# A change to a kernel

A Trainium2 kernel in Tile for eight cores. Each change is traced through the code before it is run; then its result is given, and at the end why.

## The inputs

From the reference program:

~~~python
D_MODEL = 1024
BATCH = 1
SEQ = 512
DEPTH = 1
N_MEM = 256
A_HEADS = 8
A_HEAD_DIM = 64
A_WIDTH = A_HEADS * A_HEAD_DIM
IDX_HEADS = 8
IDX_DIM = 64
TOPK_MAX = 256
Q_BLOCK = 128
CONV_WIDTH = 512
CONV_K = 3
X_HEADS = 4
X_HEAD_DIM = D_MODEL // X_HEADS
D_FF = 2816
ROPE_THETA = 10000.0
EPS = 1e-6
SPLITS = (A_WIDTH, A_HEAD_DIM, A_HEAD_DIM, IDX_HEADS * IDX_DIM, IDX_DIM, IDX_HEADS,
          CONV_WIDTH, CONV_WIDTH, CONV_WIDTH, D_MODEL, D_MODEL)
IN_WIDTH = (A_WIDTH + 2 * A_HEAD_DIM + IDX_HEADS * IDX_DIM + IDX_DIM + IDX_HEADS
            + 3 * CONV_WIDTH + 2 * D_MODEL)
kernel_name = "hybrid_dsa_shortconv_gated_block"
_drawn_inputs = setup_float32
def setup_float32(seed: int = 0) -> dict:
    key = jax.random.key(0)
    ks = iter(jax.random.split(key, 32))
    def w(shape, fan_in):
        return jax.random.normal(next(ks), (DEPTH,) + shape, jnp.float32) * fan_in ** -0.5
    def gain(n):
        return 1.0 + 0.05 * jax.random.normal(next(ks), (DEPTH, n), jnp.float32)
    x = jax.random.normal(next(ks), (BATCH, SEQ, D_MODEL), jnp.float32)
    mem = jax.random.normal(next(ks), (BATCH, N_MEM, D_MODEL), jnp.float32)
    return {
        "x": x,
        "mem": mem,
        "ffn1_pre_g": gain(D_MODEL),
        "ffn1_post_g": gain(D_MODEL),
        "ffn1_w1": w((D_MODEL, D_FF), D_MODEL),
        "ffn1_w3": w((D_MODEL, D_FF), D_MODEL),
        "ffn1_w2": w((D_FF, D_MODEL), D_FF),
        "mix_pre_g": gain(D_MODEL),
        "mix_post_g": gain(D_MODEL),
        "w_in": w((D_MODEL, IN_WIDTH), D_MODEL),
        "conv_w": w((CONV_K, CONV_WIDTH), CONV_K),
        "w_a_out": w((A_WIDTH, D_MODEL), A_WIDTH),
        "w_b_out": w((CONV_WIDTH, D_MODEL), CONV_WIDTH),
        "w_out": w((D_MODEL, D_MODEL), D_MODEL),
        "mem_g": gain(D_MODEL),
        "xattn_pre_g": gain(D_MODEL),
        "xattn_post_g": gain(D_MODEL),
        "xattn_w_q": w((D_MODEL, D_MODEL), D_MODEL),
        "xattn_w_kv": w((D_MODEL, 2 * D_MODEL), D_MODEL),
        "xattn_w_o": w((D_MODEL, D_MODEL), D_MODEL),
        "ffn2_pre_g": gain(D_MODEL),
        "ffn2_post_g": gain(D_MODEL),
        "ffn2_w1": w((D_MODEL, D_FF), D_MODEL),
        "ffn2_w3": w((D_MODEL, D_FF), D_MODEL),
        "ffn2_w2": w((D_FF, D_MODEL), D_FF),
    }
def setup_float32(seed=0):
    import zlib
    import numpy as np
    out = dict(_drawn_inputs(seed))
    spreads = {}
    factors = {'ffn2_pre_g': 3.087, 'ffn2_post_g': 4.123}
    for name, (base, spread) in spreads.items():
        noise = np.random.default_rng([zlib.crc32(name.encode()), seed]).standard_normal(out[name].shape)
        drawn = base * np.exp(spread * noise) if base else spread * noise
        out[name] = __import__('jax').numpy.asarray(drawn.astype(out[name].dtype))
    for name, factor in factors.items():
        out[name] = (out[name] * factor).astype(out[name].dtype)
    return out
def setup_inputs():
    return {k: jnp.asarray(v).astype(jnp.bfloat16) for k, v in setup_float32(0).items()}
~~~

## The kernel

This version passes the check below. Parts that the changes do not touch are left out, as marked.

~~~python
import numpy as np
import ml_dtypes
from concourse import mybir
import concourse.bass as bass
BF = mybir.dt.bfloat16
F32 = mybir.dt.float32
A = mybir.AluOpType
ACTF = mybir.ActivationFunctionType
AX = mybir.AxisListType
P = 128
T = 512
D = 1024
TOK = 64
NDT = 8
FF = 352
EPS = 1e-6
NIT = 5
def input_shard_spec():
    m = ("core_a", "core_b", "hbm")
    return {
        "x": (None, m, None),
        "ffn1_w1": (None, None, m),
        "ffn1_w3": (None, None, m),
        "ffn1_w2": (None, m, None),
        "ffn2_w1": (None, None, m),
        "ffn2_w3": (None, None, m),
        "ffn2_w2": (None, m, None),
    }
# ... lines 29 to 49 left out
def kernel(tc, ins, outs):
    nc = tc.nc
    V, S, G, PE = nc.vector, nc.scalar, nc.gpsimd, nc.tensor
# ... lines 53 to 58 left out
    with tc.sbuf_pool(name="keep", bufs=1) as kp, tc.sbuf_pool(name="work", bufs=2) as wp, tc.psum_pool(name="ps", bufs=7) as pp, tc.psum_pool(name="pw", bufs=1) as pwp, tc.manual_schedule():
        def ps(name):
            t = pp.tile([P, 512], F32, tag="ps", name=name)
            return t
        def load(out, in_):
            nc.sync.dma_start(out=out, in_=in_)
        def pieces(w, src, rows, cols, gates=()):
            n = -(-cols // 712)
            c = -(-cols // n)
            for k in range(rows):
                for row, g in gates:
                    if row == k:
                        S.copy(w[0:1, k, 0:1], g)
                for j in range(0, cols, c):
                    load(w[:, k, j:min(j + c, cols)], src[:, k, j:min(j + c, cols)])
        wps = pwp.tile([P, 512], F32, name="wps")
        def warm(n):
            for _ in range(n):
                PE.matmul(wps[:], lhsT=ident, rhs=cb[:], start=True, stop=True)
        def v3(ap):
            return ap.rearrange("p (k t) -> p k t", t=TOK)
        def fl(t):
            return t[:].rearrange("p k t -> p (k t)")
        def bt(r, n=8):
            return r[:].unsqueeze(1).to_broadcast([P, n, TOK])
        def bg(g, n=8):
            return g.unsqueeze(2).to_broadcast([P, n, TOK])
        def small(nm, n=1, dt=F32):
            return wp.tile([P, n], dt, tag=nm, name=nm)
        B0 = kp.tile([P, 4096], BF, name="B0")
        B1 = kp.tile([P, 4096], BF, name="B1")
        B2 = kp.tile([P, 4096], BF, name="B2")
        def halves(b):
            return [b[:, i * 2048:(i + 1) * 2048].rearrange("p (r f) -> p r f", r=8) for i in range(2)]
        def quarters(b):
            return [b[:, i * 1024:(i + 1) * 1024].rearrange("p (r f) -> p r f", r=8) for i in range(4)]
        u1_r, u2_r = halves(B0), halves(B1)
        rvA, rvB = quarters(B1), quarters(B2)
        mkv_r = B2[:].rearrange("p (r f) -> p r f", r=8)
        kvx_r = kp.tile([P, 8, 192], BF, name="kvx_r")
        rr_r = kp.tile([P, 8, TOK], F32, name="rr_r")
        halo_r = kp.tile([P, 8, 8], BF, name="halo_r")
        gnames = ["mem_g", "ffn1_post_g", "mix_pre_g", "mix_post_g", "xattn_pre_g", "xattn_post_g", "ffn2_pre_g", "ffn2_post_g"]
        xo = kp.tile([TOK, D], BF, name="xo")
        load(xo[:], ins["x"][0])
        cb = kp.tile([P, 512], BF, name="cb")
        load(cb[:], cb_d[:, :])
        ident, dup, swap, ones = (cb[:, i * P:(i + 1) * P] for i in range(4))
        gv1 = kp.tile([8, P], BF, name="gv1")
        load(gv1[:], ins["ffn1_pre_g"][0, :].rearrange("(o p) -> o p", p=P))
        gv = kp.tile([76, P], BF, name="gv")
        def ffn_w13(n):
            w1 = kp.tile([P, NDT, FF], BF, tag="w1", name=n + "w1")
            w3 = kp.tile([P, NDT, FF], BF, tag="w3", name=n + "w3")
            s1 = ins[n + "_w1"][0].rearrange("(o p) f -> p o f", p=P)
            s3 = ins[n + "_w3"][0].rearrange("(o p) f -> p o f", p=P)
            for k in range(0, NDT, 2):
                load(w1[:, k:k + 2, :], s1[:, k:k + 2, :])
                load(w3[:, k:k + 2, :], s3[:, k:k + 2, :])
            return w1, w3
        def ffn_w2(n):
            w2 = kp.tile([P, 3, D], BF, tag="w2", name=n + "w2")
            s2 = ins[n + "_w2"][0]
            pieces(w2, s2[0:256, :].rearrange("(o p) f -> p o f", p=P), 2, D)
            for j in range(2):
                load(w2[0:96, 2, j * 512:(j + 1) * 512], s2[256:352, j * 512:(j + 1) * 512])
            return w2
        f1w13 = ffn_w13("ffn1")
        eps_t = kp.tile([P, 2], F32, name="eps_t")
        V.memset(eps_t[:, 0:1], EPS)
        V.memset(eps_t[:, 1:2], 4 * EPS)
        dm = kp.tile([P, 2], F32, name="dm")
        def preload(func, after):
            S.activation(dm[0:1, 0:1], after, func, scale=0.0)
        preload(ACTF.Sqrt, eps_t[0:1, 0:1])
        with tc.collective(replica_groups=groups, shared_outs=[B0[:], B1[:], B2[:], kvx_r[:], halo_r[:], rr_r[:]], sems=21) as cc:
            sems = list(cc.sems)
            def allgather(dst, src):
                s = sems.pop(0)
                inc = cc.remote_dma_broadcast_einops(dst, src, remote_sem=s, repeat="R p f -> S p R f")
                cc.wait_inc(s, inc, acquire=[dst])
            def alltoall(dst, src):
                s = sems.pop(0)
                inc = cc.remote_dma_broadcast_einops(dst, src, remote_sem=s, rearrange="R p S f -> S p R f")
                cc.wait_inc(s, inc, acquire=[dst])
            g1p = ps("g1p")
            g1T = kp.tile([P, 8], F32, name="g1T")
            u1 = kp.tile([P, 8, TOK], BF, tag="u2", name="u1")
            xT = kp.tile([P, 8, TOK], BF, tag="hb", bufs=2, name="xT")
            xsq = kp.tile([P, 8, TOK], BF, tag="u", name="xsq")
            gT = kp.tile([P, 76], F32, name="gT")
            rr = kp.tile([P, TOK], F32, name="rr")
            def gcol(n):
                i = gnames.index(n)
                return gT[:, i * 8:(i + 1) * 8]
# ... lines 154 to 167 left out
            for k in range(NDT):
                PE.matmul(sxp[:, 0:TOK], lhsT=ones, rhs=xsq[:, k, :], start=(k == 0), stop=(k == NDT - 1))
            S.activation(rr[:], sxp[:, 0:TOK], ACTF.Sqrt, bias=eps_t[:, 0:1], scale=1.0 / D)
            preload(ACTF.Silu, rr[0:1, 0:1])
            V.reciprocal(rr[:], rr[:])
            allgather(rr_r[:], rr[:])
            Sx = kp.tile([P, TOK], F32, tag="hss", bufs=2, name="Sx")
            V.tensor_copy(Sx[:], sxp[:, 0:TOK])
            for i in range(2):
                V.tensor_copy(xT[:, 4 * i:4 * i + 4, :], v3(ups[i][:, 0:256]))
            R_all = rr_r[:].rearrange("p r f -> p (r f)")
            warm(2)
            for i, n in enumerate(gnames):
                S.dma_start(out=gv[i * 8:(i + 1) * 8, :], in_=ins[n][0, :].rearrange("(o p) -> o p", p=P))
            S.dma_start(out=gv[64:76, :], in_=ins["conv_w"][0].rearrange("k (c p) -> (k c) p", p=P))
            def wload(name, lo, hi, rows=8, tag=None, gates=()):
                w = kp.tile([P, rows, hi - lo], BF, tag=tag or f"{name}_{lo}", name=f"{name}_{lo}")
                pieces(w, ins[name][0][:, lo:hi].rearrange("(o p) f -> p o f", p=P), rows, hi - lo, gates)
                return w
            memt = [kp.tile([P, D], BF, tag=f"mem{i}", name=f"mem{i}") for i in range(2)]
            for i in range(2):
# ... lines 189 to 192 left out
            core_t = kp.tile([P, 136], F32, name="core_t")
            load(core_t[:], core_d[bass.ds(pid, 1), :, :].rearrange("o p f -> (o p) f"))
            w_qa = wload("w_in", 0, 512)
            mask_t = kp.tile([P, T], BF, name="mask_t")
            load(mask_t[:], mask_d[bass.ds(pid, 1), :, :].rearrange("o p f -> (o p) f"))
            w_cv = kp.tile([P, 8, 1024], BF, tag="w_in_1736", name="w_in_1736")
# ... lines 199 to 201 left out
            CH = ((0, 2), (2, 2), (4, 2), (6, 1), (7, 1))
            def ffn_a(rhs, w13, nm, mid=None):
                w1, w3 = w13
                acc = {}
                order = [(k, m, wi) for k in range(4) for m in range(3) for wi in range(2)]
                order2 = [(k, m, wi) for m in range(3) for wi in range(2) for k in range(4, 8)]
                hid = []
                def mm(k, m, wi):
                    if k == 0:
                        acc[m, wi] = ps(f"{nm}a{m}{wi}")
                    PE.matmul(acc[m, wi][0:msz[m], :], lhsT=(w1, w3)[wi][:, k, m * P:m * P + msz[m]], rhs=rhs(k), start=(k == 0), stop=(k == NDT - 1))
                for o in order:
                    mm(*o)
                if mid:
                    mid()
                for k, m, wi in order2:
                    mm(k, m, wi)
                    if (k, wi) == (7, 1):
                        sl = wp.tile([P, T], F32, tag="w2k", bufs=4, name=nm + "silu")
                        hb_ = wp.tile([P, T], F32, tag="w2k", bufs=4, name=nm + "hb")
                        h = kp.tile([P, T], BF, tag=f"hid{m}", name=f"{nm}hid{m}")
                        n = msz[m]
                        for q in range(2 if m == 2 else 1):
                            cs = slice(q * 256, q * 256 + 256) if m == 2 else slice(0, 512)
                            V.tensor_tensor(sl[0:n, cs], acc[m, 0][0:n, cs], R_all[0:n, cs], A.mult)
                            S.activation(sl[0:n, cs], sl[0:n, cs], ACTF.Silu)
                        V.tensor_tensor(hb_[0:n, :], acc[m, 1][0:n, :], R_all[0:n, :], A.mult)
                        for q in range(2 if m == 2 else 1):
                            cs = slice(q * 256, q * 256 + 256) if m == 2 else slice(0, 512)
                            V.tensor_tensor(h[0:n, cs], sl[0:n, cs], hb_[0:n, cs], A.mult)
                        hid.append(h)
                preload(ACTF.Sqrt, sl[0:1, 0:1])
                return hid
            f1fs = {}
            fs3 = []
            def rv1(c):
                d0, n = CH[c]
                return B1[:, d0 * 512:(d0 + n) * 512].rearrange("p (r f) -> p r f", r=8)
            def ffn_b(hid, w2, c):
                d0, n = CH[c]
                if c < 3:
                    fs = kp.tile([P, 8, n, TOK], BF, tag=f"fs{c}", name=f"f1fs{c}")[:]
                else:
                    if c == 3:
                        fs3.append(kp.tile([P, 2, 8, 1, TOK], BF, tag="fs3", name="f1fs3"))
# ... lines 247 to 252 left out
                if n == 2:
                    V.tensor_copy(fs[:, :, 0, :], src[0])
                    S.copy(fs[:, :, 1, :], src[1])
                else:
                    V.tensor_copy(fs[:, 0:4, 0, :], src[0][:, 0:4])
                    S.copy(fs[:, 4:8, 0, :], src[0][:, 4:8])
                alltoall(rv1(c), fs.rearrange("p r i t -> p r (i t)"))
                f1fs[c] = fs
            class Norm:
                def __init__(self, nm, g1, scale, eps, hb, Sx, g2):
                    self.nm, self.scale, self.eps, self.hb, self.Sx, self.g2 = nm, scale, eps, hb, Sx, g2
                    self.g1 = gcol(g1)
                    self.parts = []
                    self.tt = kp.tile([P, 8, TOK], BF, tag="tt", bufs=1, name=nm + "tt")
                    if g2:
                        self.tg = kp.tile([P, 8, TOK], BF, tag="tg_", bufs=1, name=nm + "tg")
                        self.st12 = ps(nm + "st12")
                    self.st0 = ps(nm + "st0")
                def chunk(self, c, F):
                    nm, (d0, n) = self.nm, CH[c]
                    sl = slice(d0, d0 + n)
                    sq = wp.tile([P, 2, TOK], BF, tag="sq2", bufs=4, name=nm + "sq")
# ... lines 275 to 277 left out
                    if self.g2:
                        pr = wp.tile([P, 2, 2, TOK], BF, tag="pr", bufs=4, name=nm + "pr")
# ... lines 280 to 283 left out
                def stats(self, c):
                    sq, pr = self.parts[c]
                    n, last = CH[c][1], len(CH) - 1
                    for i in range(n):
                        PE.matmul(self.st0[:, 0:TOK], lhsT=ones, rhs=sq[:, i, :], start=(c == 0 and i == 0), stop=(c == last))
                    if self.g2:
                        for i in range(n):
                            PE.matmul(self.st12[:, 0:2 * TOK], lhsT=ones, rhs=pr[:, i, :, :], start=(c == 0 and i == 0), stop=(c == last))
                def rstd(self):
                    r = kp.tile([P, TOK], F32, tag="rstd", bufs=2, name=self.nm + "r")
                    S.activation(r[:], self.st0[:, 0:TOK], ACTF.Sqrt, bias=eps_t[:, self.eps:self.eps + 1], scale=1.0 / D)
                    V.reciprocal(r[:], r[:])
                    return r
                def finish(self, xg, ready=None):
                    nm = self.nm
                    r = self.rstd()
                    rb = small("nrb", TOK, BF)
                    V.tensor_copy(rb[:], r[:])
                    hg = kp.tile([P, 8, TOK], BF, tag="hg", bufs=1, name=nm + "hg")
                    for i in range(2):
                        sl = slice(4 * i, 4 * i + 4)
                        V.tensor_tensor(hg[:, sl], self.tg[:, sl], bt(rb, 4), A.mult)
                        V.tensor_tensor(hg[:, sl], hg[:, sl], xg[:, sl], A.add)
                        if ready:
                            ready(i, hg)
                    a = small("na", TOK)
                    V.tensor_tensor(a[:], self.st12[:, TOK:2 * TOK], r[:], A.mult)
                    V.scalar_tensor_tensor(a[:], self.st12[:, 0:TOK], 2.0, a[:], A.mult, A.add)
                    V.tensor_tensor(a[:], a[:], r[:], A.mult)
                    hss = kp.tile([P, TOK], F32, tag="hss", bufs=2, name=nm + "hss")
                    V.tensor_tensor(hss[:], a[:], self.Sx[:], A.add)
                    r2 = kp.tile([P, TOK], F32, tag="rstd2", bufs=2, name=nm + "r2")
                    S.activation(r2[:], hss[:], ACTF.Sqrt, bias=eps_t[:, 0:1], scale=1.0 / D)
                    V.reciprocal(r2[:], r2[:])
                    return hg, r2, r, hss
                def residual(self, r, hf):
                    nm = self.nm
                    m = kp.tile([P, 8, TOK], F32, tag="fs0", name=nm + "m")
                    G.tensor_tensor(m[:], self.tt[:], bt(r), A.mult)
                    h = kp.tile([P, 8, TOK], F32, tag="h", bufs=2, name=nm + "h")
                    G.tensor_tensor(h[:], m[:], hf[:], A.add)
                    return h
            def next_in(h, gname, nm):
                hb = kp.tile([P, 8, TOK], BF, tag="hb", bufs=2, name=nm + "hb")
                G.tensor_copy(hb[:], h[:])
                xg = kp.tile([P, 8, TOK], BF, tag="xg", bufs=2, name=nm + "xg")
                G.tensor_tensor(xg[:], h[:], bg(gcol(gname)), A.mult)
                return hb, xg
            xs = {}
            def own_x():
                gvp = ps("gvp")
                PE.matmul(gvp[:, 0:76], lhsT=gv[:, :], rhs=ident[0:76, 0:76], start=True, stop=True)
                V.tensor_copy(gT[:], gvp[:, 0:76])
                xg1 = kp.tile([P, 8, TOK], BF, tag="xg", bufs=2, name="xg1")
                G.tensor_tensor(xg1[:], xT[:], bg(gcol("mix_pre_g")), A.mult)
                xs.update(xg=xg1)
            mss = kp.tile([P, 4], F32, name="mss")
            def mem_stats(i):
                mj = wp.tile([P, D], BF, tag="w2k", bufs=4, name="mj")
                S.activation(mj[:], memt[i][:], ACTF.Square, accum_out=mss[:, i:i + 1])
            hid = ffn_a(lambda k: u1_r[k // 4][:, :, (k % 4) * TOK:(k % 4 + 1) * TOK], f1w13, "f1")
            own_x()
            mdg = kp.tile([P, 2, P], BF, name="mdg")
            KO, IO, VO = 0, 640, 64
            wk5t = kp.tile([P, 5, NDT, 128], BF, tag="wk5", name="wk5t")
# ... lines 349 to 357 left out
            def wk_run(n):
                for _ in range(n):
                    if wk_ops:
                        V.tensor_copy(*wk_ops.pop(0))
            wkvmT = kp.tile([P, 4096], BF, tag="wkvmT", name="wkvmT")
            wkv = wkvmT[:, 0:2048].rearrange("p (a k f) -> p a k f", a=2, k=8)
            mT = wkvmT[:, 2048:4096].rearrange("p (k f) -> p k f", k=8)
            mts = []
            def mem_evac():
                for k2, pt in mts:
                    S.copy(mT[:, k2 * 2:k2 * 2 + 2, :].rearrange("p k f -> p (k f)"), pt[:])
                mts.clear()
            def mem_transpose(k2):
                pt = ps("mpt")
                for k in range(2):
                    for i in range(2):
                        PE.matmul(pt[:, k * 256 + i * P:k * 256 + (i + 1) * P], lhsT=memt[i][:, (k2 * 2 + k) * P:(k2 * 2 + k + 1) * P], rhs=mdg[:, i, :], start=True, stop=True)
                mts.append((k2, pt))
# ... lines 376 to 379 left out
            mem_stats(1)
            S.activation(mss[:, 2:4], mss[:, 0:2], ACTF.Sqrt, bias=eps_t[:, 0:1], scale=1.0 / D)
            wk_run(5)
            ffn_b(hid, f1w2, 2)
            wk_run(3)
            V.reciprocal(mss[:, 2:4], mss[:, 2:4])
            for i in range(2):
                V.tensor_scalar(mdg[:, i, :], ident, mss[:, 2 + i:3 + i], None, A.mult)
            N1 = Norm("n1", "ffn1_post_g", 0.5, 0, xT, Sx, "mix_pre_g")
            reds = {}
            def fc(c):
                d0, n = CH[c]
                red = ps("red")
                rv = rv1(c)
                for s in range(8):
                    PE.matmul(red[:, 0:n * TOK], lhsT=ident, rhs=rv[:, s, :], start=(s == 0), stop=(s == 7))
                N1.chunk(c, red[:, 0:n * TOK])
            ffn_b(hid, f1w2, 3)
            ffn_b(hid, f1w2, 4)
# ... lines 399 to 410 left out
            fc(3)
            N1.stats(2)
            warm(1)
            fc(4)
            N1.stats(3)
            N1.stats(4)
            mem_transpose(0)
            mem_transpose(1)
            mem_transpose(2)
            warm(2)
            hg, r2, r1, hss1 = N1.finish(xs["xg"])
            preload(ACTF.Exp, r2[0:1, 0:1])
            mem_evac()
            mem_transpose(3)
            mem_evac()
            def proj(pt, c0, w, col, m, x):
                for k in range(NDT):
                    PE.matmul(pt[0:m, c0:c0 + TOK], lhsT=w[:, k, col:col + m], rhs=x[:, k, :], start=(k == 0), stop=(k == NDT - 1))
            kp5 = ps("kp5")
            for j in range(5):
                proj(kp5, j * TOK, wk5[j], 0, P, hg)
            cr = kp.tile([P, TOK], F32, name="cr")
            sr = kp.tile([P, TOK], F32, name="sr")
            V.tensor_tensor(cr[:], core_t[:, 0:64], r2[:], A.mult)
            V.tensor_tensor(sr[:], core_t[:, 64:128], r2[:], A.mult)
            kvx = kp.tile([P, 3, TOK], BF, name="kvx")
            ka = wp.tile([P, 2, TOK], F32, tag="ka", bufs=1, name="ka")
            kb = wp.tile([P, 2, TOK], F32, tag="kb", bufs=1, name="kb")
            k5 = kp5[:, 0:320].rearrange("p (j t) -> p j t", t=TOK)
            V.tensor_tensor(ka[:], k5[:, 0:2, :], bt(cr, 2), A.mult)
            V.tensor_tensor(kb[:], k5[:, 2:4, :], bt(sr, 2), A.mult)
            V.tensor_tensor(kvx[:, 0:2, :], ka[:], kb[:], A.add)
            V.tensor_tensor(kvx[:, 2, :], k5[:, 4, :], r2[:], A.mult)
            allgather(kvx_r[:], fl(kvx))
            u = kp.tile([P, 8, TOK], BF, tag="u", name="u")
            G.tensor_tensor(u[:], hg[:], bt(r2), A.mult)
            for i in range(2):
                for k in range(0, 8, 4):
                    load(wkv[:, i, k:k + 4], ins["xattn_w_kv"][0, k * P:(k + 4) * P, bass.ds(pid * P + i * D, P)].rearrange("(o p) f -> p o f", p=P))
            w_g.append(wload("w_in", 3784, 4808))
            for k in range(0, 8, 4):
                G.tensor_tensor(mT[:, k:k + 4], mT[:, k:k + 4], gcol("mem_g")[:, k:k + 4].unsqueeze(2).to_broadcast([P, 4, 256]), A.mult)
            qraw = kp.tile([P, 8, TOK], BF, tag="hid2", name="qraw")
            qT = kp.tile([P, 8, TOK], BF, name="qT")
            qp = ps("qp")
            for t in range(4):
                proj(qp, t * TOK, w_kq, 128 + t * P, P, hg)
            S.copy(qraw[:, 0:4, :], v3(qp[:, 0:256]))
            wip = ps("wip")
            for k in range(NDT):
                PE.matmul(wip[0:TOK, 0:8], lhsT=hg[:, k, :], rhs=w_kq[:, k, 704:712], start=(k == 0), stop=(k == NDT - 1))
            wcol = kp.tile([P, 4], F32, name="wcol")
            for half in range(2):
                V.tensor_copy(wcol[half * 64:(half + 1) * 64, :].rearrange("p (a b) -> p a b", b=2),
                              wip[0:TOK, 0:8].rearrange("p (b h a) -> p h a b", b=2, h=2)[:, half])
            wsel = kp.tile([P, 4, P], BF, name="wsel")
            for j in range(4):
                V.tensor_scalar(wsel[:, j, :], dup, wcol[:, j:j + 1], None, A.mult)
            proj(qp, 4 * TOK, w_qa, 0, P, hg)
            qsp = ps("qsp")
            PE.matmul(qsp[:, 0:256], lhsT=swap, rhs=qraw[:, 0:4, :].rearrange("p k t -> p (k t)"), start=True, stop=True)
            def rope(o):
                q1 = wp.tile([P, 4, TOK], F32, tag="q1", bufs=1, name="q1")
                q2 = wp.tile([P, 4, TOK], F32, tag="q2", bufs=1, name="q2")
                V.tensor_tensor(q1[:], qraw[:, o:o + 4, :], bt(cr, 4), A.mult)
                V.tensor_tensor(q2[:], v3(qsp[:, o * TOK:(o + 4) * TOK]), bt(sr, 4), A.mult)
                V.tensor_tensor(qT[:, o:o + 4, :], q1[:], q2[:], A.add)
            rope(0)
            for t in range(1, 4):
                proj(qp, (4 + t) * TOK, w_qa, t * P, P, hg)
            S.copy(qraw[:, 4:8, :], v3(qp[:, 256:512]))
            JS = ((0, 0), (0, 2), (64, 0), (64, 2))
            sc = ps("sc")
            rps = []
            for j, (b, t0) in enumerate(JS):
                rp = ps("rp")
                PE.matmul(rp[:], lhsT=qT[b:b + 64, t0:t0 + 2, :], rhs=kvx_r[b:b + 64, :, 64:128], start=True, stop=True)
                rps.append(rp)
            for j in range(4):
                rl = wp.tile([P, T], BF, tag="rl", bufs=3, name="rl")
                if j % 2 == 0:
                    S.activation(rl[:], rps[j][:], ACTF.Relu)
                else:
                    V.tensor_scalar(rl[:], rps[j][:], 0.0, None, A.max)
                PE.matmul(sc[:], lhsT=wsel[:, j, :], rhs=rl[:], start=(j == 0), stop=(j == 3))
            fill = []
            def q_proj(pt, c0, w, col, x, nk=NDT):
                for k in range(nk):
                    fill.append(lambda k=k: PE.matmul(pt[:, c0:c0 + TOK], lhsT=w[:, k, col:col + P], rhs=x[:, k, :], start=(k == 0), stop=(k == nk - 1)))
            def run(n):
                for _ in range(min(n, len(fill))):
                    fill.pop(0)()
# ... lines 503 to 506 left out
            sh = kp.tile([P, T], F32, tag="mem1", name="sh")
# ... lines 508 to 513 left out
            cv = kp.tile([P, 8, TOK], F32, tag="mem0", name="cv")
            cj = kp.tile([P, T], BF, tag="mA", name="cj")
            cja = kp.tile([P, T], BF, tag="mg", name="cja")
            off = kp.tile([P, 2], F32, name="off")
# ... lines 518 to 520 left out
            io8 = kp.tile([P, 8], F32, name="io8")
# ... lines 522 to 529 left out
            def ev0():
                S.copy(cv[:], v3(cvp[:]))
                cext = kp.tile([P, 4, TOK + 2], F32, tag="hid1", name="cext")
                G.tensor_tensor(cext[:, :, 2:], cv[:, 0:4, :], cv[:, 4:8, :], A.mult)
                halo_s = kp.tile([P, 4, 2], BF, name="halo_s")
                G.tensor_copy(halo_s[:], cext[:, :, TOK:TOK + 2])
                allgather(halo_r[:], halo_s[:].rearrange("p a b -> p (a b)"))
                hs = wp.tile([P, 8, 8], F32, tag="hsel", bufs=1, name="hsel")
# ... lines 538 to 542 left out
                z = kp.tile([P, 4, TOK], F32, tag="xq", name="z")
                zt = kp.tile([P, 4, TOK], F32, tag="hid0", name="zt")
                def cw(j):
                    return cwv[:, j * 4:(j + 1) * 4].unsqueeze(2).to_broadcast([P, 4, TOK])
# ... lines 547 to 556 left out
            def ev1():
                cvb = kp.tile([P, 4, TOK], F32, tag="mkv_s", name="cvb")
                S.copy(cvb[:], v3(st["cbp"][:, 0:256]))
                yb = kp.tile([P, 4, TOK], BF, tag="yb", name="yb")
                G.tensor_tensor(yb[:], st["z"][:], cvb[:], A.mult)
                st["yb"] = yb
                st["gp"] = []
                for i in range(2):
                    gp = ps("gp")
                    for t in range(8):
                        q_proj(gp, t * TOK, w_g[i], t * P, u)
                    st["gp"].append(gp)
            tg = [kp.tile([P, 8, TOK], BF, name=f"tg{i}") for i in range(2)]
            def gate(i):
                S.activation(tg[i][:], v3(st["gp"][i][:]), ACTF.Tanh, scale=0.5)
# ... lines 572 to 610 left out
            zz = wp.tile([P, T], F32, tag="w2k", bufs=4, name="zz")
# ... lines 612 to 620 left out
            mb = kp.tile([P, T], BF, name="mb")
# ... lines 622 to 628 left out
            vN = kp.tile([P, 4, P], BF, name="vN")
# ... lines 630 to 645 left out
            mB = kp.tile([P, 8, TOK], BF, tag="hid1", name="mB")
            pTp = kp.tile([P, 4, 512], BF, tag="w_in_1224", name="pT")
            pes, sms, dgs = [], [], []
            def soft(j):
                ml = wp.tile([P, T], F32, tag="w2k", bufs=4, name="ml")
                mx = small(f"mx{j}")
                V.tensor_tensor_reduce(ml[:], lps[j][:], mb[:], -0.125, 3e38, A.add, A.min, mx[:])
                pe = wp.tile([P, T], BF, tag="rl", bufs=3, name="pe")
                sm = small(f"sm{j}")
                S.activation(pe[:], ml[:], ACTF.Exp, bias=mx[:], scale=-1.0, accum_out=sm[:])
                pes.append(pe)
                sms.append(sm)
            def norm_t(j):
                V.reciprocal(sms[j][:], sms[j][:])
                dg = wp.tile([P, P], BF, tag="dg", name="dg")
                V.tensor_scalar(dg[:], ident, sms[j][:], None, A.mult)
                tp = ps("tp")
                for t in range(4):
                    PE.matmul(tp[:, t * P:(t + 1) * P], lhsT=pes[j][:, t * P:(t + 1) * P], rhs=dg[:], start=True, stop=True)
                return tp
            op_ = ps("op")
            def evac_t(j, tp):
                dst = pTp[:, :, j * P:(j + 1) * P]
                if j % 2 == 0:
                    V.tensor_copy(dst, tp[:].rearrange("p (a b) -> p a b", b=P))
                else:
                    S.copy(dst, tp[:].rearrange("p (a b) -> p a b", b=P))
            def pv(j):
                for t in range(4):
                    PE.matmul(op_[:, j * P:(j + 1) * P], lhsT=vN[:, t, :], rhs=pTp[:, t, j * P:(j + 1) * P], start=(t == 0), stop=(t == 3))
            soft(0)
            soft(1)
            soft(2)
            t0_ = norm_t(0)
            soft(3)
            t1_ = norm_t(1)
            evac_t(0, t0_)
            t2_ = norm_t(2)
            t3_ = norm_t(3)
            evac_t(1, t1_)
            evac_t(2, t2_)
            evac_t(3, t3_)
            warm(2)
            pv(0)
            pv(1)
            pv(2)
            warm(1)
            pv(3)
            oT = kp.tile([P, 4, TOK], BF, tag="oT", name="oT")
            V.tensor_copy(oT[0:64], v3(op_[0:64, 0:256]))
            S.copy(oT[64:128], v3(op_[64:128, 256:512]))
            warm(2)
            V.scalar_tensor_tensor(fl(mB), fl(tg[1]), 1.0, ybp[:], A.add, A.mult)
            mkv_s = kp.tile([P, 512], BF, name="mkv_s")
            S.copy(mkv_s[:], mkp[:])
            allgather(mkv_r, mkv_s[:])
            preload(ACTF.Sqrt, sms[3][0:1, 0:1])
            mA = kp.tile([P, 8, TOK], BF, tag="mA", name="mA")
            mg = kp.tile([P, 8, TOK], BF, tag="mg", name="mg")
            for i in range(2):
# ... lines 706 to 711 left out
                V.tensor_tensor(mg[:, sl, :], mA[:, sl, :], mB[:, sl, :], A.add)
            def dense(w, rhs, nm, N, nwarm=5):
                for c, (d0, n) in enumerate(CH):
                    pt = ps(nm)
                    for i in range(n):
                        for k in range(NDT):
                            PE.matmul(pt[:, i * TOK:(i + 1) * TOK], lhsT=w[:, k, (d0 + i) * P:(d0 + i + 1) * P], rhs=rhs[:, k, :], start=(k == 0), stop=(k == NDT - 1))
                    N.chunk(c, pt[:, 0:n * TOK])
                    if c:
                        N.stats(c - 1)
                N.stats(len(CH) - 1)
                warm(nwarm)
            N2 = Norm("n2", "mix_post_g", 1.0, 1, hb1, hss1, "xattn_pre_g")
            dense(w_o, mg, "M", N2)
            ug, r4, r3, hss2 = N2.finish(xg2)
            preload(ACTF.Exp, r4[0:1, 0:1])
            h2 = N2.residual(r3, h1)
            hb2, xg3 = next_in(h2, "ffn2_pre_g", "h2")
            xq = kp.tile([P, 8, TOK], BF, tag="xq", name="xq")
            for i in range(2):
                xqp = ps("xqp")
                for t in range(4):
                    for k in range(NDT):
                        PE.matmul(xqp[:, t * TOK:(t + 1) * TOK], lhsT=w_xq[:, k, (4 * i + t) * P:(4 * i + t + 1) * P], rhs=ug[:, k, :], start=(k == 0), stop=(k == NDT - 1))
                V.tensor_tensor(xq[:, 4 * i:4 * i + 4], v3(xqp[:, 0:256]), bt(r4, 4), A.mult)
            xls = []
            for i in range(2):
                xl = ps("xl")
                for hh in range(2):
                    o, h = 64 * hh, 2 * i + hh
                    for e in range(2):
                        PE.matmul(xl[o:o + 64, 0:256], lhsT=xq[:, 2 * h + e, :], rhs=mkv_r[:, 2 * h + e, 0:256], start=(e == 0), stop=(e == 1))
                xls.append(xl)
            warm(4)
            xmx = small("xmx", 2)
            xsm = small("xsm", 2)
            xpe = kp.tile([P, 2, 256], BF, tag="tg0", name="xpe")
            xdg = kp.tile([P, 2, P], BF, name="xdg")
            xpT = kp.tile([P, 4, P], BF, tag="tg1", name="xpT")
            for i in range(2):
                V.tensor_reduce(xmx[:, i:i + 1], xls[i][:, 0:256], AX.X, A.max)
                V.tensor_scalar(xmx[:, i:i + 1], xmx[:, i:i + 1], -0.0625, None, A.mult)
                S.activation(xpe[:, i, :], xls[i][:, 0:256], ACTF.Exp, bias=xmx[:, i:i + 1], scale=0.0625, accum_out=xsm[:, i:i + 1])
            preload(ACTF.Sqrt, xsm[0:1, 1:2])
            for i in range(2):
                V.reciprocal(xsm[:, i:i + 1], xsm[:, i:i + 1])
                V.tensor_scalar(xdg[:, i, :], ident, xsm[:, i:i + 1], None, A.mult)
                xtp = ps("xtp")
                for mt in range(2):
                    PE.matmul(xtp[:, mt * P:(mt + 1) * P], lhsT=xpe[:, i, mt * P:(mt + 1) * P], rhs=xdg[:, i, :], start=True, stop=True)
                V.tensor_copy(xpT[:, 2 * i:2 * i + 2, :], xtp[:, 0:256].rearrange("p (a b) -> p a b", b=P))
            warm(2)
            xoa = kp.tile([P, 8, TOK], BF, tag="mA", name="xoa")
            for i in range(2):
                xop2 = ps("xop2")
                for r in range(4):
                    for mt in range(2):
                        PE.matmul(xop2[:, r * TOK:(r + 1) * TOK], lhsT=mkv_r[:, 4 * i + r, 256 + mt * P:256 + (mt + 1) * P], rhs=xpT[:, 2 * i + mt, (r // 2) * 64:(r // 2) * 64 + 64], start=(mt == 0), stop=(mt == 1))
                if i == 0:
                    V.tensor_copy(xoa[:, 0:4], v3(xop2[:, 0:256]))
                else:
                    S.copy(xoa[:, 4:8], v3(xop2[:, 0:256]))
            warm(1)
            N3 = Norm("n3", "xattn_post_g", 1.0, 0, hb2, hss2, "ffn2_pre_g")
            dense(w_xo, xoa, "C", N3, 12)
            fg, r6, r5, _ = N3.finish(xg3, lambda i, t: allgather(u2_r[i], t[:, i * 4:i * 4 + 4, :].rearrange("p k t -> p (k t)")))
            preload(ACTF.Silu, r6[0:1, 0:1])
            allgather(rr_r[:], r6[:])
            h3 = N3.residual(r5, h2)
            hid = ffn_a(lambda k: u2_r[k // 4][:, :, (k % 4) * TOK:(k % 4 + 1) * TOK], f2w13, "f2")
            g4 = gcol("ffn2_post_g")
            fin_r = halves(B0)
            H = 32
            sts = {}
            parts = {}
            tt4 = kp.tile([P, 2, 8, H], BF, tag="tt", name="tt4")
            h4b = kp.tile([P, 2, 8, H], BF, tag="hg", name="h4b")
            h3v = h3[:].rearrange("p k (a t) -> p a k t", a=2)
            def up_b(a, c, mid=None):
                fs = kp.tile([P, 8, 4, H], BF, tag=f"fs{2 * a + c}", name=f"f2fs{a}{c}")
                def mm(po, dt, m):
                    PE.matmul(po, lhsT=f2w2[0:msz[m], m, dt * P:(dt + 1) * P],
                              rhs=hid[m][0:msz[m], :].rearrange("p (r t) -> p r t", t=TOK)[:, :, a * H:(a + 1) * H], start=(m == 0), stop=(m == 2))
                def evac(i, src):
                    if i % 2 == 0:
                        V.tensor_copy(fs[:, :, i:i + src.shape[2], :], src)
                    else:
                        S.copy(fs[:, :, i:i + src.shape[2], :], src)
# ... lines 800 to 820 left out
            def red_b(a, c):
                red = ps("red")
                for s in range(8):
                    PE.matmul(red[:, 0:P], lhsT=ident, rhs=rvB[2 * a + c][:, s, :], start=(s == 0), stop=(s == 7))
                F = red[:, 0:P].rearrange("p (k t) -> p k t", t=H)
                sq = wp.tile([P, 4, H], BF, tag="sq2", bufs=4, name="n4sq")
                S.activation(sq[:], F, ACTF.Square)
                V.scalar_tensor_tensor(tt4[:, a, 4 * c:4 * c + 4, :], F, 0.5, g4[:, 4 * c:4 * c + 4].unsqueeze(2).to_broadcast([P, 4, H]), A.mult, A.mult)
                parts[a, c] = sq
            def stat_b(a, c):
                if c == 0:
                    sts[a] = ps(f"n4st{a}")
                for i in range(4):
                    PE.matmul(sts[a][:, 0:H], lhsT=ones, rhs=parts[a, c][:, i, :], start=(c == 0 and i == 0), stop=(c == 1 and i == 3))
            def fin_a(a):
                r7 = kp.tile([P, H], F32, tag="rstd", bufs=2, name="r7")
                S.activation(r7[:], sts[a][:, 0:H], ACTF.Sqrt, bias=eps_t[:, 0:1], scale=1.0 / D)
                V.reciprocal(r7[:], r7[:])
                h4t = wp.tile([P, 8, H], F32, tag="q1", bufs=1, name="h4t")
                V.tensor_tensor(h4t[:], tt4[:, a], r7[:].unsqueeze(1).to_broadcast([P, 8, H]), A.mult)
                V.tensor_tensor(h4b[:, a], h4t[:], h3v[:, a], A.add)
            def fin_b(a):
                fp = ps("fp")
                for g in range(4):
                    for i in range(2):
                        PE.matmul(fp[g * H:(g + 1) * H, i * P:(i + 1) * P], lhsT=h4b[:, a, 2 * g + i, :], rhs=ident, start=True, stop=True, tile_position=(0, g * H))
                fin_s = kp.tile([P, 256], BF, tag=("oT", "yb")[a], name="fin_s")
                V.tensor_copy(fin_s[:], fp[:, 0:256])
                allgather(fin_r[a], fin_s[:])
                for g in range(4):
                    nc.sync.dma_start(out=outs[0][0].rearrange("(r t) d -> t r d", t=TOK)[a * H:(a + 1) * H, :, g * 256:(g + 1) * 256], in_=fin_r[a][g * H:(g + 1) * H])
# ... lines 852 to 867 left out
~~~

## The check

Each version is built for the chip and then run in the instruction-level simulator with its race detector on. The run must end, and the outputs must be finite and agree with the reference within bounds. A version can fail by a data race, a semaphore race, a deadlock, NaN or inf, wrong values, a read of memory that it has not written, or a refusal by the build. The simulator fills memory that was never written with NaN and refuses most reads of bytes that still belong to an earlier tile. Tile gives a tile its slot at its first write; tiles of one tag take their slots in the order in which the code first writes them, while other ready work may be reordered; a deadlock over slots is found when the kernel is built.

## Change 1, to the kernel above

~~~diff
--- before.py
+++ after.py
@@ -176,7 +176,7 @@
             for i in range(2):
                 V.tensor_copy(xT[:, 4 * i:4 * i + 4, :], v3(ups[i][:, 0:256]))
             R_all = rr_r[:].rearrange("p r f -> p (r f)")
-            warm(2)
+            warm(4)
             for i, n in enumerate(gnames):
                 S.dma_start(out=gv[i * 8:(i + 1) * 8, :], in_=ins[n][0, :].rearrange("(o p) -> o p", p=P))
             S.dma_start(out=gv[64:76, :], in_=ins["conv_w"][0].rearrange("k (c p) -> (k c) p", p=P))
@@ -218,17 +218,15 @@
                     mm(k, m, wi)
                     if (k, wi) == (7, 1):
                         sl = wp.tile([P, T], F32, tag="w2k", bufs=4, name=nm + "silu")
-                        hb_ = wp.tile([P, T], F32, tag="w2k", bufs=4, name=nm + "hb")
                         h = kp.tile([P, T], BF, tag=f"hid{m}", name=f"{nm}hid{m}")
                         n = msz[m]
                         for q in range(2 if m == 2 else 1):
                             cs = slice(q * 256, q * 256 + 256) if m == 2 else slice(0, 512)
                             V.tensor_tensor(sl[0:n, cs], acc[m, 0][0:n, cs], R_all[0:n, cs], A.mult)
                             S.activation(sl[0:n, cs], sl[0:n, cs], ACTF.Silu)
-                        V.tensor_tensor(hb_[0:n, :], acc[m, 1][0:n, :], R_all[0:n, :], A.mult)
                         for q in range(2 if m == 2 else 1):
                             cs = slice(q * 256, q * 256 + 256) if m == 2 else slice(0, 512)
-                            V.tensor_tensor(h[0:n, cs], sl[0:n, cs], hb_[0:n, cs], A.mult)
+                            V.tensor_tensor(h[0:n, cs], sl[0:n, cs], acc[m, 1][0:n, cs], A.mult)
                         hid.append(h)
                 preload(ACTF.Sqrt, sl[0:1, 0:1])
                 return hid
@@ -258,8 +256,13 @@
                     S.copy(fs[:, 4:8, 0, :], src[0][:, 4:8])
                 alltoall(rv1(c), fs.rearrange("p r i t -> p r (i t)"))
                 f1fs[c] = fs
+            def post_eps(hss, nm):
+                E = kp.tile([P, TOK], F32, tag="E", name=nm)
+                V.tensor_scalar(E[:], hss[:], EPS / D, EPS * EPS, A.mult, A.add)
+                return E
             class Norm:
-                def __init__(self, nm, g1, scale, eps, hb, Sx, g2):
+                def __init__(self, nm, g1, scale, eps, hb, Sx, g2, E=None):
+                    self.E = E
                     self.nm, self.scale, self.eps, self.hb, self.Sx, self.g2 = nm, scale, eps, hb, Sx, g2
                     self.g1 = gcol(g1)
                     self.parts = []
@@ -291,10 +294,14 @@
                             PE.matmul(self.st12[:, 0:2 * TOK], lhsT=ones, rhs=pr[:, i, :, :], start=(c == 0 and i == 0), stop=(c == last))
                 def rstd(self):
                     r = kp.tile([P, TOK], F32, tag="rstd", bufs=2, name=self.nm + "r")
-                    S.activation(r[:], self.st0[:, 0:TOK], ACTF.Sqrt, bias=eps_t[:, self.eps:self.eps + 1], scale=1.0 / D)
+                    if self.E is not None:
+                        V.scalar_tensor_tensor(r[:], self.st0[:, 0:TOK], 1.0 / D, self.E[:], A.mult, A.add)
+                        S.activation(r[:], r[:], ACTF.Sqrt)
+                    else:
+                        S.activation(r[:], self.st0[:, 0:TOK], ACTF.Sqrt, bias=eps_t[:, self.eps:self.eps + 1], scale=1.0 / D)
                     V.reciprocal(r[:], r[:])
                     return r
-                def finish(self, xg, ready=None):
+                def finish(self, xg, ready=None, mid=None):
                     nm = self.nm
                     r = self.rstd()
                     rb = small("nrb", TOK, BF)
@@ -312,6 +319,8 @@
                     V.tensor_tensor(a[:], a[:], r[:], A.mult)
                     hss = kp.tile([P, TOK], F32, tag="hss", bufs=2, name=nm + "hss")
                     V.tensor_tensor(hss[:], a[:], self.Sx[:], A.add)
+                    if mid:
+                        mid()
                     r2 = kp.tile([P, TOK], F32, tag="rstd2", bufs=2, name=nm + "r2")
                     S.activation(r2[:], hss[:], ACTF.Sqrt, bias=eps_t[:, 0:1], scale=1.0 / D)
                     V.reciprocal(r2[:], r2[:])
@@ -385,7 +394,7 @@
             V.reciprocal(mss[:, 2:4], mss[:, 2:4])
             for i in range(2):
                 V.tensor_scalar(mdg[:, i, :], ident, mss[:, 2 + i:3 + i], None, A.mult)
-            N1 = Norm("n1", "ffn1_post_g", 0.5, 0, xT, Sx, "mix_pre_g")
+            N1 = Norm("n1", "ffn1_post_g", 0.5, 0, xT, Sx, "mix_pre_g", post_eps(Sx, "E1"))
             reds = {}
             def fc(c):
                 d0, n = CH[c]
@@ -418,11 +427,9 @@
             mem_transpose(1)
             mem_transpose(2)
             warm(2)
-            hg, r2, r1, hss1 = N1.finish(xs["xg"])
+            hg, r2, r1, hss1 = N1.finish(xs["xg"], None, mem_evac)
             preload(ACTF.Exp, r2[0:1, 0:1])
-            mem_evac()
             mem_transpose(3)
-            mem_evac()
             def proj(pt, c0, w, col, m, x):
                 for k in range(NDT):
                     PE.matmul(pt[0:m, c0:c0 + TOK], lhsT=w[:, k, col:col + m], rhs=x[:, k, :], start=(k == 0), stop=(k == NDT - 1))
@@ -456,6 +463,7 @@
             for t in range(4):
                 proj(qp, t * TOK, w_kq, 128 + t * P, P, hg)
             S.copy(qraw[:, 0:4, :], v3(qp[:, 0:256]))
+            mem_evac()
             wip = ps("wip")
             for k in range(NDT):
                 PE.matmul(wip[0:TOK, 0:8], lhsT=hg[:, k, :], rhs=w_kq[:, k, 704:712], start=(k == 0), stop=(k == NDT - 1))
@@ -466,6 +474,7 @@
             wsel = kp.tile([P, 4, P], BF, name="wsel")
             for j in range(4):
                 V.tensor_scalar(wsel[:, j, :], dup, wcol[:, j:j + 1], None, A.mult)
+            warm(3)
             proj(qp, 4 * TOK, w_qa, 0, P, hg)
             qsp = ps("qsp")
             PE.matmul(qsp[:, 0:256], lhsT=swap, rhs=qraw[:, 0:4, :].rearrange("p k t -> p (k t)"), start=True, stop=True)
@@ -486,6 +495,7 @@
                 rp = ps("rp")
                 PE.matmul(rp[:], lhsT=qT[b:b + 64, t0:t0 + 2, :], rhs=kvx_r[b:b + 64, :, 64:128], start=True, stop=True)
                 rps.append(rp)
+            warm(1)
             for j in range(4):
                 rl = wp.tile([P, T], BF, tag="rl", bufs=3, name="rl")
                 if j % 2 == 0:
@@ -664,32 +674,27 @@
                     PE.matmul(tp[:, t * P:(t + 1) * P], lhsT=pes[j][:, t * P:(t + 1) * P], rhs=dg[:], start=True, stop=True)
                 return tp
             op_ = ps("op")
-            def evac_t(j, tp):
-                dst = pTp[:, :, j * P:(j + 1) * P]
-                if j % 2 == 0:
-                    V.tensor_copy(dst, tp[:].rearrange("p (a b) -> p a b", b=P))
-                else:
-                    S.copy(dst, tp[:].rearrange("p (a b) -> p a b", b=P))
             def pv(j):
                 for t in range(4):
                     PE.matmul(op_[:, j * P:(j + 1) * P], lhsT=vN[:, t, :], rhs=pTp[:, t, j * P:(j + 1) * P], start=(t == 0), stop=(t == 3))
+            def evac(j, eng):
+                (V.tensor_copy if eng is V else S.copy)(pTp[:, :, j * P:(j + 1) * P], tps[j][:].rearrange("p (a b) -> p a b", b=P))
+            tps = []
             soft(0)
             soft(1)
             soft(2)
-            t0_ = norm_t(0)
+            tps.append(norm_t(0))
             soft(3)
-            t1_ = norm_t(1)
-            evac_t(0, t0_)
-            t2_ = norm_t(2)
-            t3_ = norm_t(3)
-            evac_t(1, t1_)
-            evac_t(2, t2_)
-            evac_t(3, t3_)
-            warm(2)
+            tps.append(norm_t(1))
+            tps.append(norm_t(2))
+            evac(0, V)
+            evac(1, S)
             pv(0)
+            tps.append(norm_t(3))
+            evac(2, V)
+            evac(3, S)
             pv(1)
             pv(2)
-            warm(1)
             pv(3)
             oT = kp.tile([P, 4, TOK], BF, tag="oT", name="oT")
             V.tensor_copy(oT[0:64], v3(op_[0:64, 0:256]))
@@ -742,7 +747,7 @@
                     for e in range(2):
                         PE.matmul(xl[o:o + 64, 0:256], lhsT=xq[:, 2 * h + e, :], rhs=mkv_r[:, 2 * h + e, 0:256], start=(e == 0), stop=(e == 1))
                 xls.append(xl)
-            warm(4)
+            warm(6)
             xmx = small("xmx", 2)
             xsm = small("xsm", 2)
             xpe = kp.tile([P, 2, 256], BF, tag="tg0", name="xpe")
@@ -753,14 +758,16 @@
                 V.tensor_scalar(xmx[:, i:i + 1], xmx[:, i:i + 1], -0.0625, None, A.mult)
                 S.activation(xpe[:, i, :], xls[i][:, 0:256], ACTF.Exp, bias=xmx[:, i:i + 1], scale=0.0625, accum_out=xsm[:, i:i + 1])
             preload(ACTF.Sqrt, xsm[0:1, 1:2])
+            xtps = []
             for i in range(2):
                 V.reciprocal(xsm[:, i:i + 1], xsm[:, i:i + 1])
                 V.tensor_scalar(xdg[:, i, :], ident, xsm[:, i:i + 1], None, A.mult)
                 xtp = ps("xtp")
                 for mt in range(2):
                     PE.matmul(xtp[:, mt * P:(mt + 1) * P], lhsT=xpe[:, i, mt * P:(mt + 1) * P], rhs=xdg[:, i, :], start=True, stop=True)
-                V.tensor_copy(xpT[:, 2 * i:2 * i + 2, :], xtp[:, 0:256].rearrange("p (a b) -> p a b", b=P))
-            warm(2)
+                xtps.append(xtp[:, 0:256].rearrange("p (a b) -> p a b", b=P))
+            V.tensor_copy(xpT[:, 0:2, :], xtps[0])
+            S.copy(xpT[:, 2:4, :], xtps[1])
             xoa = kp.tile([P, 8, TOK], BF, tag="mA", name="xoa")
             for i in range(2):
                 xop2 = ps("xop2")
@@ -774,11 +781,12 @@
             warm(1)
             N3 = Norm("n3", "xattn_post_g", 1.0, 0, hb2, hss2, "ffn2_pre_g")
             dense(w_xo, xoa, "C", N3, 12)
-            fg, r6, r5, _ = N3.finish(xg3, lambda i, t: allgather(u2_r[i], t[:, i * 4:i * 4 + 4, :].rearrange("p k t -> p (k t)")))
+            fg, r6, r5, hss3 = N3.finish(xg3, lambda i, t: allgather(u2_r[i], t[:, i * 4:i * 4 + 4, :].rearrange("p k t -> p (k t)")))
             preload(ACTF.Silu, r6[0:1, 0:1])
             allgather(rr_r[:], r6[:])
             h3 = N3.residual(r5, h2)
             hid = ffn_a(lambda k: u2_r[k // 4][:, :, (k % 4) * TOK:(k % 4 + 1) * TOK], f2w13, "f2")
+            E2 = post_eps(hss3, "E2")
             g4 = gcol("ffn2_post_g")
             fin_r = halves(B0)
             H = 32
@@ -834,7 +842,8 @@
                     PE.matmul(sts[a][:, 0:H], lhsT=ones, rhs=parts[a, c][:, i, :], start=(c == 0 and i == 0), stop=(c == 1 and i == 3))
             def fin_a(a):
                 r7 = kp.tile([P, H], F32, tag="rstd", bufs=2, name="r7")
-                S.activation(r7[:], sts[a][:, 0:H], ACTF.Sqrt, bias=eps_t[:, 0:1], scale=1.0 / D)
+                V.scalar_tensor_tensor(r7[:], sts[a][:, 0:H], 1.0 / D, E2[:, a * H:(a + 1) * H], A.mult, A.add)
+                S.activation(r7[:], r7[:], ACTF.Sqrt)
                 V.reciprocal(r7[:], r7[:])
                 h4t = wp.tile([P, 8, H], F32, tag="q1", bufs=1, name="h4t")
                 V.tensor_tensor(h4t[:], tt4[:, a], r7[:].unsqueeze(1).to_broadcast([P, 8, H]), A.mult)
~~~

### Trace

1. Hunks in order.
 - `warm(2)` becomes `warm(4)` after the rr gather; bank `wps`.
 - `ffn_a` drops `hb_` (tag `w2k`) and its R multiply; `h` now multiplies `sl` by PSUM `acc[m, 1]`.
 - New `post_eps` writes a [128,64] F32 tile, tag `E`; `Norm` takes `E`.
 - `rstd` gets a branch using `E`; `finish` gets `mid`, called before r2.
 - `N1` receives `post_eps(Sx, "E1")`.
 - `N1.finish` runs `mem_evac` as `mid`; both `mem_evac()` calls around `mem_transpose(3)` go.
 - One `mem_evac()` is added after `S.copy(qraw[:, 0:4, :], ...)`.
 - `warm(3)` comes before `proj(qp, 4 * TOK, ...)`, `warm(1)` after the `rp` matmuls.
 - The attention `tp` evacuations are reordered through the list `tps`; two warms go.
 - `warm(4)` becomes `warm(6)`; xtp copies come after both transposes, the second on S; a `warm(2)` goes.
 - `hss3` is kept, `E2` is made after the second `ffn_a`, and `fin_a` uses it.

2. Warm calls. Each writes `wps[:]` with `start=True, stop=True` from `ident` and `cb`, both loaded long before. All are PE writes in one bank that nobody else uses, and the PSUM page states that matmuls complete in program order. They only add time.

3. Does dropping R from the second FFN factor keep the value? Before, f = R·f', where R = 1/sqrt(ss/D + EPS). Post-norm gives f/sqrt(mean f² + EPS) = f'/sqrt(mean f'² + EPS/R²). EPS/R² = EPS·ss/D + EPS². `V.tensor_scalar(E[:], hss[:], EPS / D, EPS * EPS, A.mult, A.add)` is exactly that. For N1, ss is `Sx`, a copy of `sxp[:, 0:TOK]`, from which `rr` was made. For the last norm, ss is `hss3`, from which `r6`, the gathered R, was made. In `finish`, `st12[:, 0:TOK]` is scaled by r once and `st12[:, TOK:2*TOK]` by r twice, so the cross and square terms match f' with the new r. The algebra holds. The body of `chunk` is partly left out, so its details are not judged.

4. Are the operands legal? `V.tensor_tensor(h[0:n, cs], sl[0:n, cs], acc[m, 1][0:n, cs], A.mult)` has one PSUM input and SBUF output. `V.scalar_tensor_tensor(r[:], self.st0[:, 0:TOK], 1.0 / D, self.E[:], ...)` also has one PSUM tensor. The PSUM page permits VectorE at most one. For m=2, n=96 and the two `cs` halves cover 512 columns.

5. Slots of `acc`, `E`, `hss`. `acc[m, 1]` is held until Silu ends; six accumulators plus `gvp` make 7 of the 7 `ps` buffers, and V and S wait only on earlier PE work, so no circular wait appears. Tag `E` has one slot: E1 is last read in N1's rstd, E2 is written after the second `ffn_a`. Tag `hss` has two: Sx, n1hss, n2hss (over Sx), n3hss (over n1hss). N2.finish's `self.Sx` read of n1hss precedes n3hss in V's order, and nothing is allocated after n3hss, so E2 reads live data. `E2[:, a * H:(a + 1) * H]` is 0:32 and 32:64, the own tokens in `h3v`'s order.

6. `mem_evac` as `mid`. At that point `mts` holds k2 = 0, 1, 2 from `mem_transpose(0)` to `(2)`. The S copies write `mT[:, 0:2]`, `[2:4]`, `[4:6]`, then `mts.clear()`. After `preload`, `mem_transpose(3)` fills a `pt` bank and appends k2 = 3. No copy of it follows there any more: the `mem_evac()` behind it was removed.

7. Does anything read `mT[:, 6:8]` before the moved `mem_evac()`? Walking the code after `mem_transpose(3)`: `kp5` projections, `kvx`, `allgather(kvx_r[:], ...)`, `u`, loads of `wkv`, `w_g.append(...)`, and then
 `for k in range(0, 8, 4): G.tensor_tensor(mT[:, k:k + 4], mT[:, k:k + 4], gcol("mem_g")[:, k:k + 4]..., A.mult)`.
 Trip k = 0 reads `mT[:, 0:4]`, written by the evacuations of k2 = 0 and 1. Trip k = 4 reads `mT[:, 4:8]`: 4:6 came from k2 = 2, but 6:8 comes only from k2 = 3. The added `mem_evac()` stands after `S.copy(qraw[:, 0:4, :], v3(qp[:, 0:256]))`, and `qraw` is created below this G loop. So the G read is traced before the write.

8. Could another line fill those bytes first? `mT` is `wkvmT[:, 2048:4096]` viewed as 8 blocks of 256, so blocks 6 and 7 are columns 3584 to 4095. The `wkv` loads write 0:2048 only. Every printed write of `mT` is in `mem_evac` or is the G multiply itself. Four lines after `mem_transpose` (376-379) are left out, but in the version before, the k2 = 3 copy was the producer of blocks 6 and 7, and its bank is not produced until `mem_transpose(3)`.
 Could dependency tracking put S ahead of G? Tile derives its edges from access order in the code, so the later S copy becomes a write after G's read and waits for it. The wrong order is enforced, not left to chance.

9. Consequence. G multiplies 512 columns per partition that hold the simulator's NaN fill (or whatever tile last used the slot). Later S overwrites blocks 6 and 7 with raw transposed memory, so `mem_g` is never applied to them: the final numbers would be finite but lack the gain on a quarter of the model dimension. The unwritten read comes first.

10. PSUM while mpt3 waits longer: mpt3, kp5 and qp are live, with st0 and st12 released by V inside finish and mpt0-2 released by `mid`. The copy of mpt3 waits only on S's order behind the qp copy, so 7 buffers suffice among the printed lines.

11. Attention reorder. `tps` gets 0, 1, 2 before evac 0 and 1, then pv(0), then tp3. With tp0-2, op_ and possibly mkp and ybp (allocated in omitted lines), tp3 reuses a buffer freed by evac(0), which V runs after norm_t(2) and before norm_t(3). `dg` has two buffers: the third needs tp0's matmuls, the fourth tp1's, both earlier on PE. `pe` has three: soft(3) needs pe0 free after norm_t(0), which is ahead. Each `pv(j)` follows its `evac(j, ...)`. No circular wait shows.

12. xtp. `xtps[0]` and `xtps[1]` are separate banks, copied by V and S into `xpT[:, 0:2]` and `xpT[:, 2:4]` before xop2 reads them. This closes.

13. Weighing. The norm algebra and the slot orders hold. The moved evacuation leaves `mT[:, 6:8]` unwritten when GpSimd reads it, on every schedule since the order is the code's. The lost gain on those blocks is a second effect, met later; NaN propagation is cut off by the overwrite. The forecast is that the version fails at the read of never-written bytes of `mT`.

Verdict before the run: it reads memory that it has not written, or goes out of bounds (chance of passing: 4 in 100).

### Result

The version read memory that it had not written, or went out of bounds.

~~~text
concourse.bass_interp.WorkerFailure: Worker process crashed during simulation: 1 (exit code 1), 2 (exit code 1), 3 (exit code 1), 4 (exit code 1), 5 (exit code 1), 6 (exit code 1), 7 (exit code 1), 8 (exit code 1)
Worker 1 raised RuntimeError: Attempt to read data for sbuf tensor wkvmT_325 (id: 45) accessed memory that's partially uninitialized
(The other workers' errors are in this exception's `raised`, and on stderr.)
~~~

## Trying a fix

Step 7 found it: `wkvmT_325` (id 45) is the tile under `mT`, and its "partially uninitialized" part is blocks 6 and 7. The repair must trace their copy before the `mem_g` multiply; moving the multiply below `mem_evac()` keeps the change's late copy.

~~~diff
--- before.py
+++ after.py
@@ -456,6 +456,4 @@
                     load(wkv[:, i, k:k + 4], ins["xattn_w_kv"][0, k * P:(k + 4) * P, bass.ds(pid * P + i * D, P)].rearrange("(o p) f -> p o f", p=P))
             w_g.append(wload("w_in", 3784, 4808))
-            for k in range(0, 8, 4):
-                G.tensor_tensor(mT[:, k:k + 4], mT[:, k:k + 4], gcol("mem_g")[:, k:k + 4].unsqueeze(2).to_broadcast([P, 4, 256]), A.mult)
             qraw = kp.tile([P, 8, TOK], BF, tag="hid2", name="qraw")
             qT = kp.tile([P, 8, TOK], BF, name="qT")
@@ -465,4 +463,6 @@
             S.copy(qraw[:, 0:4, :], v3(qp[:, 0:256]))
             mem_evac()
+            for k in range(0, 8, 4):
+                G.tensor_tensor(mT[:, k:k + 4], mT[:, k:k + 4], gcol("mem_g")[:, k:k + 4].unsqueeze(2).to_broadcast([P, 4, 256]), A.mult)
             wip = ps("wip")
             for k in range(NDT):
~~~

All four evacuations now precede both multiplies in the code, so every block is written and then gets its gain once. No printed line between the old and new places reads `mT`, and no tile is added. GpSimd waits for the copy behind `qp`, which needs nothing from that multiply. What remains is what the first fault hid, such as the numerics of `E`. Chance of passing: 85 in 100.

The patched version passed the check.

The pass bears out the cause and shows the message gone; the patched version was not run on a chip. The patch cures the fault and keeps the late copy of k2 = 3. It gives up the early start of trip k = 0, which needs blocks 0 to 3 alone: moving just trip k = 4 was another place to mend (not run). The left-out attention lines brought no fault, but the change's other hunks were not run singly.

## Why change 1 failed

Tile takes its dependencies from the order of accesses in the code, and the check refuses most reads of bytes that nothing has written, G's read here among them. In the kernel before the change, the `mem_evac()` straight after `mem_transpose(3)` protected the same multiply.

A chip would be harmed too (not run): G would read stale bytes, and S would then store blocks 6 and 7 without `mem_g`, for a quarter of the model dimension. The code's order settles this.

The trace in hindsight. The forecast was right. Step 7 decided it by placing the G loop above the moved `mem_evac()`; steps 6 and 8 supplied the missing k2 = 3 copy and the bytes.

Step 10 is false in "waits only on S's order behind the qp copy": that S copy also waits for the matmuls of `mem_transpose(3)` and, in the failing version, for G's read of `mT[:, 4:8]`, as step 8 itself says. This does not change the outcome.

Step 5 is false in "V and S wait only on earlier PE work": V also waits for the gathered `rr_r` and for S's Silu, and S waits for V's product. None of these printed waits is on later PE work, so this does not touch the outcome. Its "held until Silu ends" is short of the mark too: `acc[m, 1]` is held until the product into `h`, which follows Silu, has read it.

Step 11 rested partly on left-out lines (`mkp`, `ybp`). Its claim that tp3 reuses a buffer freed by evac(0) is unsupported: by its own count tp0-2, `op_`, `mkp` and `ybp` hold six of the seven buffers, so tp3 can take the seventh. The failing run does not settle the norm algebra or the attention reorder; the patched version keeps both and passed the check. The lost gain on blocks 6 and 7, the second effect that step 9 names, is absent from the patched version, since the multiply now follows all four copies.

To carry over. When a change moves a write, or a call that drains a pending list such as `mem_evac()`, list what it writes at its new place and check that every block has been written before its first reader in code order, since Tile takes its dependencies from that order.
